# A change to a kernel

A Trainium2 kernel in raw Bass. Each change is traced through the code before it is run; then its result is given, and at the end why.

## The inputs

From the reference program:

~~~python
D_MODEL = 1024
BATCH = 1
SEQ = 256
DEPTH = 2
CHUNK = 64
Q_BLOCK = 128
N_MIXERS = 2
DIFF_HEADS = 8
DIFF_HEAD_DIM = D_MODEL // (2 * DIFF_HEADS)
SB_HEADS = 16
SB_HEAD_DIM = D_MODEL // SB_HEADS
N_GROUPS = 4
EXPERTS_PER_GROUP = 8
N_EXPERTS = N_GROUPS * EXPERTS_PER_GROUP
TOP_K = 2
EXPERT_HIDDEN = D_MODEL // 2
MOE_BLOCK = 128
RMS_EPS = 1e-6
SUBLN_EPS = 1e-5
CTX_LEN = 256
GRID_W = 64
F_GROUPS = 4
F_GROUP_DIM = D_MODEL // 16
F_WIDTH = F_GROUPS * F_GROUP_DIM
G_HEADS = 4
G_HEAD_DIM = D_MODEL // 16
G_WIDTH = G_HEADS * G_HEAD_DIM
CHUNK_2 = 128
A_HEADS = 8
A_NOPE = D_MODEL // 16
A_ROPE = D_MODEL // 32
A_V = D_MODEL // 16
A_QK = A_NOPE + A_ROPE
A_WIDTH = A_HEADS * A_V
Q_LORA = D_MODEL // 4
KV_LORA = D_MODEL // 8
MIX_WIDTH = F_WIDTH + G_WIDTH + A_WIDTH
IN_WIDTH = 2 * F_WIDTH + 3 * G_WIDTH + Q_LORA + KV_LORA + A_ROPE + A_WIDTH
ROPE_BASE = 10000.0
EPS = 1e-6
_drawn_inputs = setup_inputs
def setup_inputs(seed=0):
    out = dict(first_inputs(seed))
    for name, value in second_inputs(seed + 1).items():
        if name != "x":
            out[name + "_2"] = value
    return out
def setup_inputs(seed=0):
    import zlib
    import numpy as np
    out = dict(_drawn_inputs(seed))
    spreads = {}
    factors = {'norm1_g': 4.693,
     'norm2_g': 3.53,
     'diff_lambda_k1': 8.0,
     'diff_lambda_q2': 8.0,
     'diff_subln_g': 5.337,
     'router_group_b': 7.454,
     'router_expert_b': 5.4,
     'final_norm_g': 2.733,
     'ctx_2': 6.105,
     'b_mod_2': 6.091,
     'norm_g_2': 7.726,
     'g_ln_g_2': 8.0,
     'g_bs_2': 8.0,
     'q_a_g_2': 8.0,
     'w_uq_2': 2.834,
     'kv_a_g_2': 8.0,
     'q_norm_g_2': 8.0,
     'k_norm_g_2': 8.0}
    for name, (base, spread) in spreads.items():
        noise = np.random.default_rng([zlib.crc32(name.encode()), seed]).standard_normal(out[name].shape)
        drawn = base * np.exp(spread * noise) if base else spread * noise
        out[name] = __import__('jax').numpy.asarray(drawn.astype(out[name].dtype))
    for name, factor in factors.items():
        out[name] = (out[name] * factor).astype(out[name].dtype)
    return out
~~~

## The kernel

This version passes the check below. Parts that the changes do not touch are left out, as marked.

~~~python
from collections import namedtuple
from contextlib import ExitStack
import concourse.bass as bass
import numpy as np
from concourse import mybir
F32 = mybir.dt.float32
I32 = mybir.dt.int32
ALU = mybir.AluOpType
ACT = mybir.ActivationFunctionType
AX = mybir.AxisListType
P = 128
D = 1024
S = 256
TT = S // P
KT = D // P
HEADS_D = 8
HEADS_S = 16
HD = 64
NG, NE = 4, 8
NX = NG * NE
FH = 512
FK = FH // P
RING = 6
KEPT = 1
SLOT = KT * 512
NBIG = -1e30
A_HEADS, A_QK, A_NOPE, A_ROPE, A_V = 8, 96, 64, 32, 64
# ... lines 28 to 48 left out
CONST_COLS = (("ident", P), ("suffix", P), ("minus", P), ("ones", P), ("before", P), ("iota", P), ("iota_over", P), ("iota_end", SLOTS),
              ("dist0", P), ("dist1", S), ("strict", 3 * P), ("prio4", NG), ("prio8", NE), ("ebase", NX))
CONST_W = sum(w for _, w in CONST_COLS)
# ... lines 52 to 54 left out
def constants():
# ... lines 56 to 64 left out
    first = np.concatenate([np.asarray(parts[n], np.float32) for n, _ in CONST_COLS], 1)
# ... lines 66 to 80 left out
class Chain:
    def __init__(self, eng, sem):
        self.eng, self.sem, self.n = eng, sem, 0
    def __call__(self, ins):
        self.n += 1
        ins.then_inc(self.sem, 1)
        self.eng.wait_ge(self.sem, self.n)
def build(nc, a, out):
    ctx = ExitStack()
    sb = lambda name, shape, dt=F32: ctx.enter_context(nc.sbuf_tensor(name, shape, dt))
    sems = {}
    def sem(name):
        if name not in sems:
            sems[name] = ctx.enter_context(nc.semaphore(name))
        return sems[name]
    with ctx:
        program(nc, a, out, sb, sem, ctx)
def program(nc, a, out, sb, sem, ctx):
    ring = sb("ring", [P, RING, SLOT])
    cst = sb("cst", [P, CONST_W])
# ... lines 101 to 107 left out
    bank = [psum[:, i, :] for i in range(8)]
# ... lines 109 to 115 left out
    ident = C["ident"]
# ... lines 117 to 132 left out
    line = rows[:, 4, 512:1024]
# ... lines 134 to 150 left out
    def line_rows(k, n, c):
        return rows[32 * k + c:32 * (k + n - 1) + c + 1:32, 4, 512:1024]
    cond = small[:, 0:24].rearrange("p (c t) -> p c t", c=3)
# ... lines 154 to 157 left out
    col_set = [[small[:, at_ + 8 * k:at_ + 8 * k + 8] for k in range(3)] for at_ in (488, 368, 392, 416, 440, 464)]
# ... lines 159 to 161 left out
    hT = carve(KT, S)
# ... lines 163 to 175 left out
    lqk = carve(4, HD)
    o_sq = hf_[:, 4 * S:8 * S].rearrange("p (u e) -> p u e", u=8)
    sub_col = small[:, 96:97]
# ... lines 179 to 226 left out
    rt_free = y_turn_at + TT * D + S + cut.at
# ... lines 228 to 234 left out
    loads = ["diff_w_in"] * 6 + ["diff_w_out"] * 2, ["sb_w_in"] * 6 + ["sb_w_out"] * 2
    EARLY = (2, 1)
    Y0_AT = (4, 5, 6, 7, 8)
    L_BASE = [4, 12 + 3 * NX - EARLY[0]]
    M_BASE = [12, 20 + 3 * NX - EARLY[0]]
    def expert_item(l, e, j):
        return M_BASE[l] + 3 * e - min(e, EARLY[l]) + j + l * sum(at_ <= e for at_ in Y0_AT)
    def y0_item(k):
        return M_BASE[1] + 3 * Y0_AT[k] - EARLY[1] + k
    def early_down(l, e):
        if e:
# ... lines 246 to 252 stand in the diff
    SPLIT_AT = 7
    SPLIT = expert_item(1, SPLIT_AT, 0)
    def gu_bank(l, e):
        return bank[0 if l or e >= TAIL else e % 2]
    def down_bank(l, e):
        return 5 + (0 if l and e < TAIL else e % 2)
    def slot(n):
        return n % RING if n < SPLIT else (n - SPLIT) % (RING - KEPT)
    def turn_of(n):
        return sum(slot(m) == slot(n) for m in range(n))
    def loaded(eng, n):
        eng.wait_ge(sem(f"loaded{slot(n)}"), 16 * (turn_of(n) + (slot(n) >= 4)))
    def free(n):
# ... lines 266 to 273 stand in the diff
    TURN = ((4, 5, 6, 3), (4, 5, 6, 0))
    def pair_half(n0, t, half):
        lo, hi = sorted((slot(n0), slot(n0 + 1)))
        c = t * 512 + half * S
        return ring[:, lo:hi + 1:hi - lo, c:c + S]
    block = ctx.enter_context(nc.Block())
    SECTIONS = {"f": (0, 512), "gv": (512, 512), "gq": (1024, 512), "kv": (1536, 160), "a": (1696, 512)}
    ORDER = (("kv", "gq", "gv", "f", "a"), ("kv", "gq", "f", "gv", "a"), ("kv",), ("kv", "gq", "f", "gv", "a"))
    Y0_BANKS = (4, 7)
    class Cut2:
        def __init__(self, first, count):
            self.room, self.at = ring[:, first:first + count, :].rearrange("p r n -> p (r n)"), 0
# ... lines 286 to 330 left out
    space_y = Space(
        hT=turned_y.rearrange("p (t s) -> p t s", t=KT), q=rows[:, 0:2, :].rearrange("p a b -> p (a b)").rearrange("p (h s) -> p h s", h=A_HEADS),
# ... lines 333 to 338 left out
    space_x = Space(
        hT=h_x, q=q_x, cqT=cq_x, w_fm=w_fm, w_gs=w_gs, tok=[heads(scratch[:, 768 * k:768 * k + 768]) for k in range(2)], sqr=heads(scratch[:, 1536:2304]),
# ... lines 341 to 379 left out
    def bank_taken(eng, f):
        if f >= 2:
# ... lines 382 to 384 left out
            eng.wait_ge(sem(name), nth(name, p, n + 1))
# ... lines 386 to 395 left out
    def section(p, s_):
        w = SECTIONS[s_][1]
        at_ = WEIGHTS2.index((p, s_)) % 2 if p else slot(y0_item(ORDER[0].index(s_)))
# ... lines 399 to 421 left out
    def mix_weights(eng, p, name):
        eng.dma_start(space(p).w_fm, a["w_fmix_2"][p // 2].rearrange("(c p) n -> p c n", p=P)).then_inc(sem(name), 16)
        eng.dma_start(space(p).w_gs, a["g_ws_2"][p // 2].rearrange("h p q -> p h q")).then_inc(sem(name), 16)
    def small_weights(eng, l, name):
        put = lambda dst, src, s_: eng.dma_start(dst, src).then_inc(sem(s_), 16)
# ... lines 427 to 430 left out
        for t_, src in ((qa_g, "q_a_g_2"), (kva_g, "kv_a_g_2"), (qn_g, "q_norm_g_2"), (kn_g, "k_norm_g_2"),
                         (ln_g, "g_ln_g_2")):
            put(t_, a[src][l:l + 1, :].to_broadcast((P, a[src].shape[1])), name)
    def small_in(eng, p):
        eng.wait_ge(*((sem("small_in"), 192), (sem("small_x"), 32), (sem("pool_weights"), 128 + 160))[min(p, 2)])
# ... lines 436 to 438 left out
    def sp_second(sp):
        last = expert_item(1, NX - 1, 2)
        sp.wait_ge(free(last), turn_of(last) + 1)
        for r, (p, what) in enumerate(WEIGHTS2):
            if r >= 2:
                sp.wait_ge(*weights_used(r - 2))
            if isinstance(what, str):
                w, src = SECTIONS[what][1], w_in_part(p // 2, what)
            else:
                w, src = 512, a["w_out_2"][p // 2][:, what * 512:(what + 1) * 512].rearrange("(t p) n -> p t n", t=KT)
# ... lines 449 to 498 left out
    def gain2(dve, link, p):
        dve.wait_ge(sem("rows2_in"), 48 * (p + 1))
        if p % 2:
            gain, _, g_ = col_set[4 + p // 2]
# ... lines 503 to 520 left out
    def keep_warm(b, n):
        for _ in range(n):
            nc.tensor.matmul(bank[b][:, 0:S], ident, cst[:, 5 * P:7 * P], start=True, stop=True, skip_group_check=True)
    def turn_stream(pe, p, ts, banks, spare=0, idle=(0, 0)):
        for i in range(TT):
            keep_warm(spare, idle[i])
            pe.wait_ge(sem("h2"), nth("h2", p, i + 1))
            for t in ts:
                dst = bank[banks[(t - ts[0]) // 2]][:, (t % 2 * TT + i) * P:(t % 2 * TT + i + 1) * P]
                src = h2[p % 2][:, i, :]
# ... lines 531 to 533 left out
    def take_turned(act, copy, p, ts, banks):
        for t in ts[::2]:
            act.wait_ge(sem("h2T_mm"), nth("h2T_mm", p, t // 2 + 1))
            if p % 2:
                gain, shift, _ = col_set[4 + p // 2]
# ... lines 539 to 543 left out
    def fill_mm(mm, p, n, halves, b):
        s_, i = fills(p)[n]
# ... lines 546 to 557 left out
    def take_fill(act, link, copy, p, n, b):
        s_, i = fills(p)[n]
        act.wait_ge(sem("in_mm"), nth("in_mm", p, n + 1))
        c0, w = SECTIONS[s_]
        src = bank[b]
# ... lines 563 to 566 left out
        elif s_ in ("f", "gq"):
# ... lines 568 to 574 left out
        V = nc.vector
# ... lines 576 to 596 left out
    def c_norm(dve, link, p):
        V = nc.vector
# ... lines 599 to 601 left out
        part = rsc[:, 4 * s + (2 if p == 2 else 0):4 * s + 4]
# ... lines 603 to 616 left out
    def v_squares(dve, link, p):
        V = nc.vector
        g_, m_, r_ = v_views(p)
# ... lines 620 to 628 left out
    def v_root(act, p):
        part = lr[:, 8 * (p % 2):8 * (p % 2) + 8]
        act.wait_ge(sem("v_ss"), nth("v_ss", p, 1))
        nc.scalar.activation(part, part, ACT.Sqrt, scale=1.0 / HD, bias=small[:, 40:41]).then_inc(sem("v_rms"), 1)
    def v_norm(dve, link, p):
        V = nc.vector
        g_, _, r_ = v_views(p)
# ... lines 636 to 640 left out
    def act_steps(act, link, copy):
# ... lines 642 to 650 left out
        def take_unit(p, n):
            k, i = units(p)[n]
            t_ = space(p).tok[n % 2]
# ... lines 654 to 766 left out
    def dve_steps(dve, link):
        V = nc.vector
        def unit_squares(p, n):
            t_, sqr = space(p).tok[n % 2], space(p).sqr
# ... lines 771 to 774 left out
        def unit_norm(p, n):
            k, i = units(p)[n]
            t_ = space(p).tok[n % 2]
# ... lines 778 to 800 left out
        def spatial_gate(p):
            g_ = proj[p % 2]
            dve.wait_ge(sem("sg_mm"), nth("sg_mm", p, 1))
            for hd in range(4):
                u_ = g_[:, :, 512 + hd * HD:512 + (hd + 1) * HD]
                src = bank[space(p).sg][:, hd * P:(hd + 1) * P].rearrange("p (t e) -> p t e", t=TT)
# ... lines 807 to 845 left out
        V = nc.vector
# ... lines 847 to 912 left out
    def pe_steps(pe, mm):
        T = nc.tensor
# ... lines 915 to 1052 left out
    def pe_second(pe, mm):
        T = nc.tensor
        turn_c, unit_mm, unit_turn, front, attention = pe_steps(pe, mm)
        def in_half(p, n):
            f, first = n // 2, n % 2 == 0
# ... lines 1058 to 1063 left out
        def out_half(p, n):
            f, first = n // 2, n % 2 == 0
# ... lines 1066 to 1103 left out
        for n, js in enumerate(X1_IN):
# ... lines 1105 to 1115 left out
    def _(sp):
        def room(n):
            if n >= RING:
                sp.wait_ge(free(n), turn_of(n))
        def weight(l, n):
            room(L_BASE[l] + n)
            if l == 0 and n == 6:
                sp.wait_ge(sem("ada_used"), KT * 2 - 3)
            W = a[loads[l][n]][0]
            if n < 6:
# ... lines 1126 to 1141 stand in the diff
            sp.wait_ge(sem("ada_used"), KT * (LAST0, LAST1)[l])
            for e in range(EARLY[l]):
                w = a["expert_w_down"][l, e].rearrange("(t p) n -> p t n", p=P)
                if e:
                    sp.dma_start(work[:, 4096:6144].rearrange("p (t n) -> p t n", t=2), w[:, 0:2, :]).then_inc(sem("first_in1"), 16)
                    sp.dma_start(rows[:, 0:2, :], w[:, 2:4, :]).then_inc(sem("first_in1"), 16)
                else:
                    sp.dma_start(work[:, 2048 * l:2048 * l + 4096].rearrange("p (t n) -> p t n", t=FK), w).then_inc(sem("first_in0"), 16)
        def pieces(l, e, n0, pair):
            count, gate_at = (2, 6) if e < NX - 1 else (4, 2)
            for j in range(2):
                room(n0 + j)
            for q in range(count):
                for j, name in enumerate(pair):
                    w = a[name][l, e].rearrange("(p t) n -> p t n", p=P)
                    ts = slice(KT // count * q, KT // count * (q + 1))
                    done = sem(f"loaded{slot(n0 + j)}") if q == count - 1 else sem(f"first_in{gate_at + q}")
                    sp.dma_start(wslot(n0 + j, KT, 512)[:, ts, :], w[:, ts, :]).then_inc(done, 16)
            room(n0 + 2)
            w = a["expert_w_down"][l, e].rearrange("(t p) n -> p t n", p=P)
            for q in range(2):
                done = sem(f"loaded{slot(n0 + 2)}") if q else sem(f"first_in{(7, 5)[e - NX + 2]}")
                sp.dma_start(wdown(n0 + 2)[:, 2 * q:2 * q + 2, :], w[:, 2 * q:2 * q + 2, :]).then_inc(done, 16)
        def expert(l, e):
            if l and e in Y0_AT:
                k = Y0_AT.index(e)
                n, s_ = y0_item(k), ORDER[0][k]
                room(n)
                sp.dma_start(section(0, s_), w_in_part(0, s_)).then_inc(sem(f"loaded{slot(n)}"), 16)
# ... lines 1171 to 1175 left out
            for j, name in enumerate(pair):
                early(l, n0 + j)
                room(n0 + j)
                sp.dma_start(wslot(n0 + j, KT, 512), a[name][l, e].rearrange("(p t) n -> p t n", p=P)).then_inc(
                    sem(f"loaded{slot(n0 + j)}"), 16)
# ... lines 1181 to 1184 left out
            sp.dma_start(wdown(n0 + 2), a["expert_w_down"][l, e].rearrange("(t p) n -> p t n", p=P)).then_inc(
                sem(f"loaded{slot(n0 + 2)}"), 16)
        def overflow(l):
            last = expert_item(l, TAIL - 1, 2)
            for n in range(last - RING + l * KEPT + 1, last + 1):
                sp.wait_ge(free(n), turn_of(n) + 1)
            for e in range(NX):
                if e:
                    sp.wait_ge(sem(f"over_pe{l}"), 5 * NOVER * e)
                for n, name in enumerate(("expert_w_gate", "expert_w_up")):
                    sp.dma_start(wslot(n, KT, 512), a[name][l, e].rearrange("(p t) n -> p t n", p=P)).then_inc(sem(f"over_in{l}"), 16)
                sp.dma_start(wdown(2), a["expert_w_down"][l, e].rearrange("(t p) n -> p t n", p=P)).then_inc(sem(f"over_in{l}"), 16)
            sp.wait_ge(sem(f"over_pe{l}"), 5 * NOVER * NX)
        for l in range(2):
            for n in range(8):
                weight(l, n)
            if l == 0:
                sp.wait_ge(sem("ada_used"), KT * 3)
            for e in range(NX):
                if e == TAIL:
                    sp.wait_ge(sem("cnt"), EACH["cnt"] * l + 1)
# ... lines 1206 to 1211 left out
    def _(pool):
        def row_load(i, src, s_):
            pool.dma_start(rows[:, i, :], src).then_inc(sem(s_), 16)
        def ada_load(i):
# ... lines 1216 to 1218 left out
            for k, n, which, c in runs(g):
                src = a["ada_w"][which] if which < 2 else a["w_mod_2"][which - 2]
                pool.dma_start(ada_in[:, i % 3, 512 * k:512 * (k + n)],
                               src[:, c * 512:(c + n) * 512].rearrange("(p t) n -> p t n", t=KT)[:, t, :]).then_inc(sem(f"ada_in{i % 3}"), 16)
        def ada_bias(g):
            for c in conds_of(g):
                for k, n, which, c0 in runs(g):
                    src = a["ada_b"][which:which + 1] if which < 2 else a["b_mod_2"][which - 2:which - 1]
                    pool.dma_start(line_rows(k, n, c - conds_of(g)[0]),
                                   src[:, c0 * 512:(c0 + n) * 512].rearrange("a (k n) -> (a k) n", k=n)).then_inc(sem("ada_bias"), 16)
        def ada_store(g):
            pool.wait_ge(sem("ada_row"), g)
            for c in conds_of(g):
                for k, n, which, c0 in runs(g):
                    at_ = which * 6 * D if which < 2 else 12 * D + ((c - 1) * 2 + which - 2) * 3 * D
                    dst = modf[:, at_ + c0 * 512:at_ + (c0 + n) * 512].rearrange("o (k n) -> (o k) n", k=n)
                    pool.dma_start(dst, line_rows(k, n, c - conds_of(g)[0])).then_inc(sem("ada_out"), 16)
        def stored(g):
            pool.wait_ge(sem("ada_out"), line_count(g))
        def norm_load(n):
            l, half = n // 2, n % 2
            r = 6 * l + 3 * half
            pool.wait_ge(sem("h_done"), TT * n)
            for dst, src in zip(col_set[n], (mod[r + 1:r + 2, :], mod[r:r + 1, :], a["norm2_g" if half else "norm1_g"][l:l + 1, :])):
                pool.dma_start(dst, src.rearrange("a (p t) -> p (a t)", p=P)).then_inc(sem("norm_in"), 16)
        def gate2_load(l):
# ... lines 1245 to 1247 left out
            for k in range(2):
                pool.dma_start(gate2[k * SLOTS:(k + 1) * SLOTS, :], mod[r:r + 1, k * FH:(k + 1) * FH].to_broadcast(
                    (SLOTS, FH))).then_inc(sem("gate2_in"), 16)
        def router_load(l):
            pool.dma_start(r_w[:, :, 0:NG], a["router_group_w"][l].rearrange("(p t) n -> p t n", t=KT)).then_inc(sem("pool_weights"), 16)
            pool.dma_start(r_w[:, :, NG:], a["router_expert_w"][l].rearrange("(p t) n -> p t n", t=KT)).then_inc(sem("pool_weights"), 16)
            pool.dma_start(r_b[:, 0:NG], a["router_group_b"][l:l + 1, :].to_broadcast((P, NG))).then_inc(sem("pool_weights"), 16)
# ... lines 1255 to 1266 stand in the diff
                ada_load(i)
                g = i // 8
                if g > LAST0 * l and i % 8 == 2:
                    ada_store(g)
                if g > LAST0 * l and i % 8 == 4:
                    stored(g)
                    ada_bias(g + 1)
                    if g in (1, 5):
                        row_load(2, mod[6 * l + 2:6 * l + 3, :].to_broadcast((P, D)), "gate1_in")
                    if g in (2, 6):
                        norm_load(2 * l + 1)
# ... lines 1278 to 1283 stand in the diff
            if l == 0:
                ada_store(LAST0)
                stored(LAST0)
                norm_load(2)
                ada_bias(LAST0 + 1)
            else:
# ... lines 1290 to 1293 left out
                for n in range(SPLIT - RING, SPLIT):
                    if slot(n) >= RING - KEPT:
                        pool.wait_ge(free(n), turn_of(n) + 1)
# ... lines 1297 to 1303 left out
            if l:
                row_load(2, a["final_norm_g"].rearrange("(a n) -> a n", a=1).to_broadcast((P, D)), "norm_in")
# ... lines 1306 to 1339 left out
    def _(act):
        link = Chain(act, sem("act_step"))
        copy = lambda o_, i_: nc.scalar.activation(o_, i_, ACT.Copy)
        def square_norm(n):
            for t in range(TT):
                if n:
                    act.wait_ge(sem("x_done" if t else "x_half"), n)
                else:
                    act.wait_ge(sem("x_in"), 16)
                link(nc.scalar.activation(h[:, t, :], x[:, t, :], ACT.Square, accum_out=ss[:, t:t + 1]))
                act.wait_ge(sem("eps"), 1)
# ... lines 1351 to 1362 stand in the diff
            for t in range(TT):
                nc.scalar.activation(h[:, t, :].rearrange("p (k c) -> p k c", k=KT), x[:, t, :].rearrange("p (c k) -> p k c", k=KT),
                                     ACT.Copy, scale=rstd[:, t:t + 1]).then_inc(sem("h_done"), 1)
        def take_qkv(l):
            for i in range(12):
                act.wait_ge(sem("qkv_mm"), EACH["qkv_mm"] * l + i + 1)
                src = bank[i % 4][:]
                if i < 8:
                    dst = (qT, kT)[i // 4][:, 2 * (i % 4):2 * (i % 4) + 2, :]
                    ins = nc.scalar.activation(dst, src.rearrange("p (c s) -> p c s", c=2), ACT.Copy,
                                               scale=HD ** -0.5 if i < 4 else 1.0)
                else:
                    ins = copy(v[:, (i - 8) // 2, (i % 2) * 512:(i % 2 + 1) * 512], src)
# ... lines 1376 to 1397 left out
        def take_oT(l):
            for j in range(4):
                act.wait_ge(sem("oT_mm"), j + 1)
                nc.scalar.activation(oT[:, 2 * j:2 * j + 2, :], bank[j][:].rearrange("p (t s) -> p t s", t=2), ACT.Copy,
                                     scale=sub_col).then_inc(sem("oT"), 1)
        def take_gathered(l, c, b):
            act.wait_ge(sem("gat_mm"), EACH["gat_mm"] * l + c + 1)
            gain, shift, _ = col_set[2 * l + 1]
# ... lines 1406 to 1415 left out
        def overflow(l):
            o_pe, o_act_done = sem(f"over_pe{l}"), sem(f"over_act{l}")
            for step in range(NX * NOVER):
                act.wait_ge(o_pe, 5 * step + 1)
                copy(o_selT.rearrange("p t n -> p (t n)"), bank[2][:, 0:S]).then_inc(o_act_done, 1)
                gain, shift, _ = col_set[2 * l + 1]
# ... lines 1422 to 1429 left out
        def experts(l):
# ... lines 1431 to 1434 left out
            for e in range(NX):
# ... lines 1436 to 1447 left out
                if l and e in Y0_AT:
# ... lines 1449 to 1451 left out
                    act.sem_inc(free(y0_item(k)), 1)
# ... lines 1453 to 1457 left out
                act.sem_inc(free(n0), 1)
                act.sem_inc(free(n0 + 1), 1)
# ... lines 1460 to 1473 left out
        nc.scalar.activation(cond, cond, ACT.Silu).then_inc(sem("cond"), 1)
# ... lines 1475 to 1506 left out
    def _(dve):
        link = Chain(dve, sem("dve_step"))
        V = nc.vector
        def ada_take(g):
            dve.wait_ge(sem("ada_used"), KT * g)
            dve.wait_ge(sem("ada_bias"), line_count(g))
            V.tensor_tensor(line, bank[7], line, ALU.add).then_inc(sem("ada_row"), 1)
        def diag(n, t):
            dve.wait_ge(sem("rms"), TT * n + t + 1)
            link(V.reciprocal(rstd[:, t:t + 1], ss[:, t:t + 1]))
            V.tensor_scalar(h[:, t, :], x[:, t, :], rstd[:, t:t + 1], None, ALU.mult).then_inc(sem("h_done"), 1)
        def gain_cols(n):
            gain, _, g_ = col_set[n]
            dve.wait_ge(sem("norm_in"), 48 * n)
            link(V.scalar_tensor_tensor(gain, gain, 1.0, g_, ALU.add, ALU.mult))
        def ada_sum(g):
            for t in range(KT):
                i = KT * (g - 1) + t
                now, before = ada_in[:, i % 3, :], ada_in[:, (i - 1) % 3, :]
                dve.wait_ge(sem(f"ada_in{i % 3}"), in_count(i))
                if t:
                    dve.wait_ge(sem("ada_used"), i)
                    ins = V.scalar_tensor_tensor(now, now, cond[:, 0, t:t + 1], before, ALU.mult, ALU.add)
                else:
# ... lines 1531 to 1549 stand in the diff
            part = kT.rearrange("p a b -> p (a b)")[:, 0:KT * (NG + NX)].rearrange("p (t n) -> p t n", t=KT)
            gain_cols(2 * l + 1)
            dve.wait_ge(sem("pool_weights"), 64 * (l + 1))
            link(V.tensor_tensor(part, r_w, of_chunk(shift), ALU.mult))
            V.tensor_reduce(kT[:, 2, 0:NG + NX], part.rearrange("p t n -> p n t"), AX.X, ALU.add).then_inc(sem("r_bias"), 1)
            link(V.tensor_tensor(r_w, r_w, of_chunk(gain), ALU.mult))
            dve.wait_ge(sem("r_bias"), 2 * l + 2)
            link(V.tensor_tensor(r_b, r_b, bank[5][:, 0:NG + NX], ALU.add))
        def update_x(n, name, scr):
# ... lines 1559 to 1567 left out
            for j in range(4):
                dve.wait_ge(sem("hT_mm"), 4 * (n + 1) + j + 1)
# ... lines 1570 to 1572 left out
                V.tensor_copy(hT[:, 2 * j:2 * j + 2, :], bank[TURN[1][j]].rearrange("p (t s) -> p t s", t=2)).then_inc(
                    sem("hT_done"), 1)
# ... lines 1575 to 1660 left out
        def choose_tail(l, i):
# ... lines 1662 to 1667 left out
            V.tensor_tensor(w_, w_, share[:, :, e:e + 1].unsqueeze(3).to_broadcast((P, TT, 2, LIST)), ALU.mult).then_inc(
# ... lines 1669 to 1747 left out
        V.memset(bank[7], 0.0).then_inc(sem("line_zero"), 1)
        link(V.memset(small[:, 40:41], 1e-6))
        V.memset(small[:, 41:42], 1e-5).then_inc(sem("eps"), 1)
        dve.wait_ge(sem("cond"), 1)
        first_norm()
        for l in range(2):
# ... lines 1754 to 1756 left out
            if l == 0:
                dve.wait_ge(sem("lam_in"), 16 * 5)
                link(V.tensor_tensor(lqk[:, 0:4:2, :], lqk[:, 0:4:2, :], lqk[:, 1:4:2, :], ALU.mult))
                V.tensor_reduce(lvec[:, 0:2], lqk[:, 0:4:2, :], AX.X, ALU.add).then_inc(sem("lam_dot"), 1)
# ... lines 1761 to 1772 left out
                for j in range(4):
                    o4 = o.rearrange("p t (h e) -> p t h e", h=HEADS_D)[:, :, 2 * j:2 * j + 2, :]
                    r4 = small[:, 80:96].rearrange("p (t h) -> p t h", t=TT)[:, :, 2 * j:2 * j + 2]
                    V.tensor_tensor(o4, o4, r4.unsqueeze(3).to_broadcast((P, TT, 2, P)), ALU.mult).then_inc(sem("sub_done"), 1)
# ... lines 1777 to 1811 left out
    def _(pe):
        T = nc.tensor
        def mm(out_, lhsT, rhs, start, stop):
            return T.matmul(out_, lhsT, rhs, start=start, stop=stop, skip_group_check=True)
        def ada_item(i):
# ... lines 1817 to 1830 stand in the diff
            ins.then_inc(sem("ada_used"), 1)
        def transpose_h(n):
            for tile in range(TT):
                if tile and n:
                    keep_warm((1, 2, 1)[n - 1], (8, 2, 8)[n - 1])
                if n % 2:
                    pe.wait_ge(sem("x_done" if tile else "x_half"), n)
                else:
                    pe.wait_ge(sem("h_done"), TT * n + tile + 1)
                for t in range(KT):
                    dst = bank[TURN[n % 2][t // 2]][:, (t % 2 * TT + tile) * P:(t % 2 * TT + tile + 1) * P]
                    src = (x if n % 2 else h)[:, tile, :]
# ... lines 1843 to 1848 stand in the diff
                n = b + (i // 2 if i < 8 else 4 + i % 2)
                if i < 10:
                    loaded(pe, n)
# ... lines 1852 to 1864 stand in the diff
                        pe.sem_inc(sem("qkv_mm"), 1)
                    else:
                        ins.then_inc(sem("qkv_mm"), 1)
                else:
                    tile = (i - 8) // 2
                    for t in range(KT):
                        ins = mm(bank[i % 4][:], hT[:, t, tile * P:(tile + 1) * P], w[:, t, :], t == 0, t == KT - 1)
                    if tile:
                        ins.then_inc(free(n), 1)
                        pe.wait_ge(free(n), turn_of(n) + 1)
# ... lines 1875 to 1879 left out
        def projection(l):
            b = L_BASE[l]
            for hf in range(2):
                loaded(pe, b + 6 + hf)
            for i in range(4):
                tile, hf = i // 2, i % 2
                w = wslot(b + 6 + hf, KT, 512)
# ... lines 1887 to 1892 left out
            for hf in range(2):
                pe.wait_ge(sem("proj_mm"), EACH["proj_mm"] * l + 4)
                pe.sem_inc(free(b + 6 + hf), 1)
# ... lines 1896 to 1940 left out
        def stick_attention():
            pe.wait_ge(sem("qkv"), 24)
            for k in range(HEADS_S + 2):
                if k < HEADS_S:
# ... lines 1945 to 1949 left out
                    mm(b[:, S:384], kT[lo:lo + HD, c, P:S], qT[lo:lo + HD, c, P:S], False, True).then_inc(sem("s_z"), 1)
# ... lines 1951 to 1957 left out
                if k >= 2:
# ... lines 1959 to 1966 left out
                    mm(b[lo:lo + HD, P:S], v[:, 1, hd], sb_a[:, j % 2, S:384], False, True).then_inc(sem("s_pv"), 1)
# ... lines 1968 to 1972 left out
        def router(l):
            pe.wait_ge(sem("pool_weights"), 64 * (l + 1))
            for tile in range(TT):
                for t in range(KT):
                    if tile == 0 and t % 2 == 0:
                        pe.wait_ge(sem("hT_done"), HT_AT[2 * l + 1] + t // 2 + 1)
# ... lines 1979 to 1991 left out
            pe.wait_ge(sem("h_done"), TT * (2 * l + 2))
# ... lines 1993 to 2007 left out
            return ins
        def gate_piece(l, e, n0):
            count, at_ = (2, 6) if e < NX - 1 else (4, 2)
            def wait(t):
                if t == KT - KT // count:
# ... lines 2013 to 2024 stand in the diff
        def turn(src):
            for j in range(2):
                ins = T.transpose(bank[2][:, j * P:(j + 1) * P], src[:, j * P:(j + 1) * P], ident)
            return ins
        def down(n, src, b, early=None, piece=None):
            w = early or [wdown(n)[:, t, :] for t in range(FK)]
            for t in range(FK):
                if piece:
                    piece(t)
                for k in range(2):
                    ins = mm(bank[b][k * SLOTS:(k + 1) * SLOTS, :], src[:, t % 2, t // 2 * SLOTS:(t // 2 + 1) * SLOTS],
                             w[t][:, k * 512:(k + 1) * 512], t == 0, t == FK - 1)
            return ins
        def overflow(l):
            o_pe, o_act_done, o_dve = (sem(f"over_{n_}{l}") for n_ in ("pe", "act", "dve"))
            pe.wait_ge(sem("out_ev"), EACH["out_ev"] * l + TAIL)
            for step in range(NX * NOVER):
# ... lines 2042 to 2044 left out
                for tile in range(TT):
                    T.transpose(bank[2][:, tile * P:(tile + 1) * P], o_sel[:, tile].rearrange("p k n -> p (k n)"), ident)
# ... lines 2047 to 2081 left out
        def experts(l):
            front, attention = pe_steps(pe, mm)[3:]
            for e in range(NX):
# ... lines 2085 to 2128 left out
                elif e < NX - 2:
                    loaded(pe, n0 + 2)
                pe.wait_ge(sem("hidT"), EACH["hidT"] * l + e + 1)
                if l and 0 < e <= TAIL:
                    pe.wait_ge(sem("out_ev"), EACH["out_ev"] * l + e)
                elif e >= 2:
                    pe.wait_ge(sem("out_ev"), EACH["out_ev"] * l + e - 1)
                ins = down(n0 + 2, hidT, down_bank(l, e), early_down(l, e) if e < EARLY[l] else None,
# ... lines 2137 to 2160 stand in the diff
                transpose_h(2)
            qkv(l)
            (diff_attention, stick_attention)[l]()
            projection(l)
            for i in (28, 29, 30) if l == 0 else (62, 63):
                ada_item(i)
# ... lines 2167 to 2170 left out
NAMES = (
    "x", "c", "norm1_g", "norm2_g", "ada_w", "ada_b", "diff_w_in", "diff_w_out", "diff_lambda_q1", "diff_lambda_k1",
    "diff_lambda_q2", "diff_lambda_k2", "diff_subln_g", "sb_w_in", "sb_w_out", "router_group_w", "router_group_b",
# ... lines 2174 to 2188 left out
~~~

## The check

Each version is built for the chip and then run in the instruction-level simulator with its race detector on. The run must end, and the outputs must be finite and agree with the reference within bounds. A version can fail by a data race, a semaphore race, a deadlock, NaN or inf, wrong values, a read of memory that it has not written, or a refusal by the build. The simulator fills memory that was never written with NaN and refuses most reads of bytes that still belong to an earlier tile.

## Change 1, to the kernel above

~~~diff
--- before.py
+++ after.py
@@ -246,7 +246,7 @@
             return [work[:, 4096:5120], work[:, 5120:6144], rows[:, 0, :], rows[:, 1, :]]
         return [work[:, 2048 * l + 1024 * t:2048 * l + 1024 * (t + 1)] for t in range(FK)]
     def early_in(eng, l, e):
-        eng.wait_ge(*((sem("first_in1"), 48) if e else (sem("first_in0"), 16 * (l + 2))))
+        eng.wait_ge(*((sem("first_in1"), 64) if e else (sem("first_in0"), 16 * (l + 3))))
     def down_done(eng, l, e):
         down = expert_item(l, e, 2)
         eng.wait_ge(*((sem("early_used"), EARLY[0] * l + e + 1) if e < EARLY[l] else (free(down), turn_of(down) + 1)))
@@ -266,8 +266,9 @@
         return sem(f"used{slot(n)}")
     def wslot(n, rows_, cols):
         return ring[:, slot(n), :].rearrange("p (t n) -> p t n", t=rows_)[:, :, 0:cols] if cols else None
-    def first_in(t):
-        return ring[:, t // 2, t % 2 * 2048:(t % 2 + 1) * 2048]
+    def first_in(a_, q):
+        return ring[:, 2 * a_ + q // 2, q % 2 * 2048:(q % 2 + 1) * 2048]
+    FIRST_TURN = (4, 5, 6, 4)
     def wdown(n):
         return ring[:, slot(n), :].rearrange("p (t n) -> p t n", t=FK)
     OVER_BANKS = (1, 3, 4, 6)
@@ -1126,16 +1127,24 @@
                 src = W[:, n * 512:(n + 1) * 512].rearrange("(p t) n -> p t n" if l else "(t p) n -> p t n", t=KT)
             else:
                 src = W[:, (n - 6) * 512:(n - 5) * 512].rearrange("(t p) n -> p t n", t=KT)
-            sp.dma_start(wslot(L_BASE[l] + n, KT, 512), src).then_inc(sem(f"loaded{slot(L_BASE[l] + n)}"), 16)
+            rest = slice(4 if l == 0 and n < 2 else 0, KT)
+            sp.dma_start(wslot(L_BASE[l] + n, KT, 512)[:, rest, :], src[:, rest, :]).then_inc(sem(f"loaded{slot(L_BASE[l] + n)}"), 16)
         for k, name in enumerate(("c", "c_2", "c_ctx_2")):
             src = a[name] if len(a[name].shape) == 2 else a[name].rearrange("(a n) -> a n", a=1)
             sp.dma_start(cond[:, k, :], src.rearrange("a (p t) -> p (a t)", p=P)).then_inc(sem("cond_in"), 16)
-        first = a["ada_w"][0][:, 0:2048].rearrange("(p t) n -> p t n", t=KT)
-        for t in range(KT):
-            sp.dma_start(first_in(t), first[:, t, :]).then_inc(sem(f"first_in{t}"), 16)
-            if t == 2:
-                sp.dma_start(cst[:], a["consts"]).then_inc(sem("consts"), 16)
-                sp.dma_start(x[:], a["x"][0].rearrange("(t p) d -> p t d", p=P)).then_inc(sem("x_in"), 16)
+        first = a["ada_w"][0][:, 0:2048].rearrange("(p t) (s a n) -> p t s a n", t=KT, s=2, a=2)
+        sp.dma_start(x[:], a["x"][0].rearrange("(t p) d -> p t d", p=P)).then_inc(sem("x_in"), 16)
+        for a_ in range(2):
+            for q in range(4):
+                for t in range(2):
+                    sp.dma_start(first_in(a_, q)[:, t * 1024:(t + 1) * 1024].rearrange("p (s n) -> p s n", s=2),
+                                 first[:, 2 * q + t, :, a_, :]).then_inc(sem(f"first_in{4 * a_ + q}"), 16)
+                if a_ == 0 and q == 1:
+                    sp.dma_start(cst[:], a["consts"]).then_inc(sem("consts"), 16)
+            if a_ == 0:
+                for n in range(2):
+                    w = a["diff_w_in"][0][:, n * 512:(n + 1) * 512].rearrange("(t p) n -> p t n", t=KT)
+                    sp.dma_start(wslot(L_BASE[0] + n, KT, 512)[:, 0:4, :], w[:, 0:4, :]).then_inc(sem("w_first"), 16)
         def early(l, n):
             if n != M_BASE[l] + RING:
                 return
@@ -1255,12 +1264,12 @@
             pool.dma_start(r_b[:, NG:NG + NX], a["router_expert_b"][l:l + 1].rearrange("a g e -> a (g e)")
                            .to_broadcast((P, NX))).then_inc(sem("pool_weights"), 16)
         pool.wait_ge(sem("line_zero"), 1)
-        pool.dma_start(line_rows(0, 4, 0), a["ada_b"][0:1, 0:2048].rearrange("a (k n) -> (a k) n", k=4)).then_inc(sem("first_bias"), 16)
-        pool.dma_start(line_rows(0, 2, 1), a["norm1_g"][0:1, :].rearrange("a (k n) -> (a k) n", k=2)).then_inc(sem("first_bias"), 16)
-        for k, name in enumerate(("diff_lambda_q1", "diff_lambda_k1", "diff_lambda_q2", "diff_lambda_k2")):
-            pool.dma_start(lqk[:, k, :], a[name][0:1, :].to_broadcast((P, HD))).then_inc(sem("lam_in"), 16)
-        pool.dma_start(sub_col, a["diff_subln_g"][0:1, :].rearrange("a p -> p a")).then_inc(sem("lam_in"), 16)
-        pool.wait_ge(sem("first_mm"), 1)
+        for s_ in range(2):
+            pool.dma_start(line_rows(2 * s_, 2, 0).rearrange("k (a j) -> k a j", a=2),
+                           a["ada_b"][0:1, s_ * D:(s_ + 1) * D].rearrange("o (a k j) -> (o k) a j", a=2, k=2)).then_inc(sem("first_bias"), 16)
+        pool.dma_start(line_rows(0, 2, 1).rearrange("k (a j) -> k a j", a=2),
+                       a["norm1_g"][0:1, :].rearrange("o (a k j) -> (o k) a j", a=2, k=2)).then_inc(sem("first_bias"), 16)
+        pool.wait_ge(sem("first_mm"), 2)
         ada_bias(1)
         for l in range(2):
             for i in range(8 * LAST0) if l == 0 else range(8 * LAST0 + 3, 8 * LAST1):
@@ -1278,6 +1287,10 @@
                         gate2_load(l)
                 if i == 2:
                     router_load(0)
+                if i == 8:
+                    for k, name in enumerate(("diff_lambda_q1", "diff_lambda_k1", "diff_lambda_q2", "diff_lambda_k2")):
+                        pool.dma_start(lqk[:, k, :], a[name][0:1, :].to_broadcast((P, HD))).then_inc(sem("lam_in"), 16)
+                    pool.dma_start(sub_col, a["diff_subln_g"][0:1, :].rearrange("a p -> p a")).then_inc(sem("lam_in"), 16)
                 if i == 8 * LAST0 + 6:
                     pool.wait_ge(sem("logits"), 1)
                     router_load(1)
@@ -1351,12 +1364,12 @@
                 nc.scalar.activation(ss[:, t:t + 1], ss[:, t:t + 1], ACT.Sqrt, scale=1.0 / D, bias=small[:, 40:41]).then_inc(sem("rms"), 1)
         def take_hT(n):
             gain, shift, _ = col_set[n]
-            if n == 0:
-                act.wait_ge(sem("first_line"), 2)
             for t in range(KT):
+                if n == 0 and t % 4 == 0:
+                    act.wait_ge(sem("first_line"), 2 + t // 2)
                 if t % 2 == 0:
                     act.wait_ge(sem("hT_mm"), 4 * n + t // 2 + 1)
-                nc.scalar.activation(hT[:, t, :], bank[TURN[0][t // 2]][:, t % 2 * S:(t % 2 + 1) * S], ACT.Identity,
+                nc.scalar.activation(hT[:, t, :], bank[(TURN[0] if n else FIRST_TURN)[t // 2]][:, t % 2 * S:(t % 2 + 1) * S], ACT.Identity,
                                      scale=gain[:, t:t + 1], bias=shift[:, t:t + 1]).then_inc(sem("hT_done"), 1)
         def scale_rows(n):
             act.wait_ge(sem("hT_done"), HT_AT[n] + 4)
@@ -1531,19 +1544,21 @@
                     ins = V.tensor_scalar(now, now, cond[:, 0, t:t + 1], None, ALU.mult)
                 ins.then_inc(sem("ada_used" if t < KT - 1 else "ada_sum"), 1)
         def first_norm():
-            dve.wait_ge(sem("consts"), 16)
             for t in range(TT):
                 diag(0, t)
-            dve.wait_ge(free(3), 1)
-            dve.wait_ge(sem("first_bias"), 32)
-            V.tensor_tensor(line, bank[7], line, ALU.add).then_inc(sem("first_line"), 1)
-            dve.wait_ge(sem("first_mm"), 1)
-            turned = bank[2].rearrange("p (i k r) -> p i k r", i=4, k=4)
-            by_row = lambda t_: t_.rearrange("p (k i) -> p i k", k=2)
-            gain, shift, g_ = col_set[0]
-            link(V.tensor_copy(by_row(g_), turned[:, :, 0:2, 1]))
-            link(V.scalar_tensor_tensor(by_row(gain), turned[:, :, 2:4, 0], 1.0, by_row(g_), ALU.add, ALU.mult))
-            V.tensor_copy(by_row(shift), turned[:, :, 0:2, 0]).then_inc(sem("first_line"), 1)
+            dve.wait_ge(sem("consts"), 16)
+            dve.wait_ge(sem("first_bias"), 48)
+            for a_ in range(2):
+                part = slice(a_ * S, (a_ + 1) * S)
+                dve.wait_ge(free(2 * a_ + 1), 1)
+                V.tensor_tensor(line[:, part], bank[7][:, part], line[:, part], ALU.add).then_inc(sem("first_line"), 1)
+                dve.wait_ge(sem("first_mm"), a_ + 1)
+                turned = bank[(3, 5)[a_]][:, 0:S].rearrange("p (i k r) -> p i k r", i=2, k=4)
+                by_row = lambda t_: t_[:, 4 * a_:4 * a_ + 4].rearrange("p (k i) -> p i k", k=2)
+                gain, shift, g_ = (by_row(t_) for t_ in col_set[0])
+                link(V.tensor_copy(g_, turned[:, :, 0:2, 1]))
+                link(V.scalar_tensor_tensor(gain, turned[:, :, 2:4, 0], 1.0, g_, ALU.add, ALU.mult))
+                V.tensor_copy(shift, turned[:, :, 0:2, 0]).then_inc(sem("first_line"), 1)
         def router_prep(l):
             gain, shift, _ = col_set[2 * l + 1]
             of_chunk = lambda c_: c_.unsqueeze(2).to_broadcast((P, KT, NG + NX))
@@ -1817,14 +1832,14 @@
             g, t, cs = group_of(i), i % KT, conds_of(group_of(i))
             if g in SUMMED:
                 pe.wait_ge(sem("ada_sum"), SUMMED.index(g) + 1)
-                pe.wait_ge(*((sem("ada_row"), g - 1) if g > 1 else (sem("first_line"), 1)))
+                pe.wait_ge(*((sem("ada_row"), g - 1) if g > 1 else (sem("first_line"), 3)))
                 for k in range(4):
                     ins = mm(bank[7][32 * k:32 * k + 1, :], C["ones"][:, 0:1], ada_in[:, i % 3, 512 * k:512 * (k + 1)], True, True)
                 ins.then_inc(sem("ada_used"), 1)
                 return
             pe.wait_ge(sem(f"ada_in{i % 3}"), in_count(i))
             if t == 0:
-                pe.wait_ge(*((sem("ada_row"), g - 1) if g > 1 else (sem("first_line"), 1)))
+                pe.wait_ge(sem("ada_row"), g - 1)
             for k in range(4):
                 ins = mm(bank[7][32 * k:32 * k + len(cs), :], cond[:, cs[0]:cs[-1] + 1, t], ada_in[:, i % 3, 512 * k:512 * (k + 1)],
                          t == 0, t == KT - 1)
@@ -1843,6 +1858,58 @@
                     ins = T.transpose(dst, src[:, t:D:KT] if n else src[:, t * P:(t + 1) * P], ident)
                     if tile and t % 2:
                         ins.then_inc(sem("hT_mm"), 1)
+        def first_product(a_, ts):
+            for t in ts:
+                if t % 2 == 0:
+                    pe.wait_ge(sem(f"first_in{4 * a_ + t // 2}"), 32)
+                for k in range(4):
+                    ins = mm(bank[7][32 * k:32 * k + 1, a_ * S:(a_ + 1) * S], cond[:, 0, t:t + 1],
+                             first_in(a_, t // 2)[:, t % 2 * 1024 + k * S:t % 2 * 1024 + (k + 1) * S], t == 0, t == KT - 1)
+                if t % 4 == 3:
+                    ins.then_inc(free(2 * a_ + t // 4), 1)
+        def first_turn(ts):
+            for t in ts:
+                for tile in range(TT):
+                    ins = T.transpose(bank[FIRST_TURN[t // 2]][:, (t % 2 * TT + tile) * P:(t % 2 * TT + tile + 1) * P],
+                                      h[:, tile, t * P:(t + 1) * P], ident)
+                if t % 2:
+                    ins.then_inc(sem("hT_mm"), 1)
+        def first_cols(a_):
+            pe.wait_ge(sem("first_line"), 2 * a_ + 1)
+            for i in range(2):
+                ins = T.transpose(bank[(3, 5)[a_]][:, i * P:(i + 1) * P], line[:, a_ * S + i * P:a_ * S + (i + 1) * P], ident)
+            ins.then_inc(sem("first_mm"), 1)
+        def qkv_part(i, ts):
+            w = wslot(L_BASE[0] + i // 2, KT, 512)
+            for c in range(2):
+                for t in ts:
+                    if i == 0 and c == 0:
+                        pe.wait_ge(sem("hT_done"), t + 1)
+                    col = (i % 2) * 256 + c * P
+                    ins = mm(bank[i][:, c * S:(c + 1) * S], w[:, t, col:col + P], hT[:, t, :], t == 0 and c == 0, t == KT - 1)
+            return ins
+        def head():
+            pe.wait_ge(sem("cond"), 1)
+            pe.wait_ge(sem("line_zero"), 1)
+            first_product(0, range(0, 4))
+            pe.wait_ge(sem("consts"), 16)
+            pe.wait_ge(sem("h_done"), TT)
+            first_turn(range(0, 6))
+            first_product(0, range(4, 6))
+            keep_warm(0, 2)
+            first_product(0, range(6, KT))
+            first_cols(0)
+            keep_warm(0, 5)
+            for i in range(4):
+                if i % 2 == 0:
+                    pe.wait_ge(sem("w_first"), 16 * (i // 2 + 1))
+                qkv_part(i, range(0, 4))
+                if i == 0:
+                    first_turn(range(6, KT))
+                elif i == 1:
+                    first_product(1, range(0, KT))
+                elif i == 2:
+                    first_cols(1)
         def qkv(l):
             b = L_BASE[l]
             for i in range(12):
@@ -1852,13 +1919,16 @@
                 if i >= 4:
                     pe.wait_ge(sem("qkv"), EACH["qkv"] * l + i - 3)
                 w = wslot(n, KT, 512)
-                if i < 8:
+                if i < 4 and l == 0:
+                    ins = qkv_part(i, range(4, KT))
+                elif i < 8:
                     for c in range(2):
                         for t in range(KT):
                             col = (i % 2) * 256 + c * P
                             if i == 0 and c == 0:
                                 pe.wait_ge(sem("hT_done"), HT_AT[2 * l] + t + 1)
                             ins = mm(bank[i % 4][:, c * S:(c + 1) * S], w[:, t, col:col + P], hT[:, t, :], t == 0, t == KT - 1)
+                if i < 8:
                     if i % 2:
                         ins.then_inc(free(n), 1)
                         pe.wait_ge(free(n), turn_of(n) + 1)
@@ -2013,12 +2083,12 @@
                     loaded(pe, n0)
                     loaded(pe, n0 + 1)
                 elif t % (KT // count) == 0:
-                    pe.wait_ge(sem(f"first_in{at_ + t * count // KT}"), 16 + 32 * (l + 1))
+                    pe.wait_ge(sem(f"first_in{at_ + t * count // KT}"), 32 * (l + 2))
             return wait
         def down_piece(l, e, n0):
             def wait(t):
                 if t == 0:
-                    pe.wait_ge(sem(f"first_in{(7, 5)[e - NX + 2]}"), 16 + 16 * (l + 1))
+                    pe.wait_ge(sem(f"first_in{(7, 5)[e - NX + 2]}"), 16 * (l + 3))
                 if t == 2:
                     loaded(pe, n0 + 2)
             return wait
@@ -2137,24 +2207,7 @@
                            down_piece(l, e, n0) if e >= NX - 2 else None)
                 ins.then_inc(sem("early_used") if e < EARLY[l] else free(n0 + 2), 1)
             scatter(l, NX - 1)
-        pe.wait_ge(sem("consts"), 16)
-        pe.wait_ge(sem("cond"), 1)
-        pe.wait_ge(sem("line_zero"), 1)
-        for t in range(KT):
-            pe.wait_ge(sem(f"first_in{t}"), 16)
-            for k in range(4):
-                ins = mm(bank[7][32 * k:32 * k + 1, :], cond[:, 0, t:t + 1], first_in(t)[:, 512 * k:512 * (k + 1)], t == 0, t == KT - 1)
-            if t % 2:
-                ins.then_inc(free(t // 2), 1)
-            if t == 5:
-                transpose_h(0)
-            elif 1 < t < KT - 1:
-                keep_warm(0, 2)
-        pe.wait_ge(sem("first_line"), 1)
-        for i in range(4):
-            ins = T.transpose(bank[2][:, i * P:(i + 1) * P], line[:, i * P:(i + 1) * P], ident)
-        ins.then_inc(sem("first_mm"), 1)
-        keep_warm(0, 5)
+        head()
         for l in range(2):
             if l:
                 keep_warm(2, 9)
~~~

### Trace

1. Hunks in order.
 - `early_in`: constants on `first_in0`/`first_in1` rise.
 - `first_in(a_, q)`: ring slots 0..3 re-cut. `FIRST_TURN = (4, 5, 6, 4)` names PSUM banks.
 - SP: `weight` loads only chunks 4..7 for items 4 and 5. `x`, the ada halves, `cst` and two half weights (on the new `w_first`) are reordered.
 - Pool: bias and gain rows in a new layout, `first_bias` total 48, `first_mm` wait 2. The `lam_in` loads move to i == 8.
 - ACT `take_hT`: `first_line` 2, then 4, with the `FIRST_TURN` banks.
 - DVE `first_norm`: two halves, reading banks 7, 3 and 5.
 - PE: `ada_item` waits, the new `head()` and helpers, split `qkv`, constants in `gate_piece` and `down_piece`. The old opening is removed.

2. The `first_in` totals. Each of the eight semaphores now gets 2 x 16 = 32.
 - `early_in`, e=1: 32 + 32 = 64. For e=0, l=0: 32 + 16 = 48; l=1: 64. These equal `16 * (l + 3)`.
 - `gate_piece`: 32 + 32(l+1) = `32 * (l + 2)`.
 - `down_piece`: 32 + 16(l+1) = `16 * (l + 3)`.
 - `first_product` waits for 32, which is both DMAs complete. All agree.

3. Ring use. `first_in(0,q)` lies in slots 0, 0, 1, 1 and `first_in(1,q)` in 2, 2, 3, 3. The increment `free(2 * a_ + t // 4)` falls at t=3 and t=7, so used0..used3 each get one. Item 6 (slot 0) has `turn_of` 1, and `room` waits for 1 after the last product read of that slot. Items 4 and 5 use fresh slots 4 and 5, and the rest load posts 16 on `loaded4`/`loaded5`, which `loaded` expects as 16*(0+1).

4. Does the new layout keep values? Source columns are (s, a, n=512). In `first_product`, k picks s = k//2 and the 256-column half k%2, written to bank 7 row 32k, columns a*256. Bias rows 2s+k hold index a*512 + k*256 + j, the same map. `first_cols` turns column i*128+p, so t = 4a + 2k + i. That is `t_[:, 4 * a_:4 * a_ + 4]` viewed as "(k i)". The norm gain sits in row 32k+1, where bank 7 still holds the memset zero. Rows 2:4 are the scale rows. The map is right.

5. PSUM accumulation. In bank 7, group a=0 is closed before group a=1 starts; its start clears bits, not data, and DVE has already read columns 0:256, since `first_cols(0)` waits `first_line` 1. In `qkv_part`, start is only at t=0, c=0. For c=1 the bits are clear, so t=0 overwrites, and t=1..3 accumulate. Chunks 4..7 add later in `qkv(0)`. Between them PE touches banks 4, 7 and 5 only, so banks 0..3 keep their partial sums.

6. Bank reuse.
 - Bank 4 receives t=0,1 and then t=6,7. PE reaches `first_turn(range(6, KT))` after `hT_done` 4 in `qkv_part(0)`, so ACT has read t=0..3.
 - Bank 5 holds t=2,3 and then `first_cols(1)`: covered by the same wait.
 - Bank 3 is read by DVE for half 0. `qkv_part(3)` writes it after `hT_done` 1, which needed `first_line` 2, posted after those reads.
 - Bank 0 receives `keep_warm` and then products on the same engine.
 - While ACT reads banks 6 and 4 for t=4..7 it has seen `first_line` 4, and PE works in banks 0..3.

7. Progress. `first_line` counts: add 1, shift 2, add 3, shift 4. ACT waits 2 and 4; PE waits 1 and 3. `first_cols(1)` needs used3 from `first_product(1)`, issued earlier on PE without waiting on ACT's t=4. SP has no wait in the opening. No cycle appears. Pool rewrites `line` in `ada_bias(1)` only after `first_mm` 2, which follows both adds and both transposes.

8. Does moving `lam_in` stall DVE? DVE waits for 80. Pool issues these loads at i=8, after `ada_load(8)`, whose wait is left out. Items 0..6 of group 1 are presumably consumed by `ada_sum(1)` on DVE, whose call is not printed. If it precedes the lambda wait, the count suffices. The printed lines do not show a cycle, nor who else uses the bytes of `lqk`.

9. DVE `first_norm` drops the consts wait before `diag`. `diag` reads only x, ss and rstd, guarded by `rms`. PE takes `consts` before the first use of `ident`, and `first_bias` is waited at its full 3 x 16. Both close.

10. `w_first`. SP issues, for n = 0 and 1 back to back, `sp.dma_start(wslot(L_BASE[0] + n, KT, 512)[:, 0:4, :], ...).then_inc(sem("w_first"), 16)`. SP waits for nothing between them. PE then does `pe.wait_ge(sem("w_first"), 16 * (i // 2 + 1))`: 16 at i=0 and 32 at i=2. Can increments of the second DMA help meet the first wait? The Trainium skill's DMA page says the semaphore counts up to 16 engines finishing separately, that completion is not FIFO per issuing engine, and that two in-flight DMAs sharing one semaphore let an earlier threshold pass early. With 15 engines done for n=0 and one already done for n=1, the value is 16 while slot 4 still lacks an engine's share. `qkv_part(0)` then reads slot 4 chunks 0..3.

11. Does anything else order the n=0 DMA before that read? PE has waited for `first_in0..3`, `consts`, `cond`, `h_done` and `first_line`, all tied to other transfers. The later `loaded(pe, 4)` covers chunks 4..7 and comes after. `hT_done` speaks of ACT and of what ACT had waited for, and `w_first` is not part of that. So the 16 threshold is the only guard for slot 4, and it is ambiguous. The 32 wait at i=2 is the full total and sound. Other multi-DMA waits here (`first_in` 32, `first_bias` 48, `lam_in` 80) take full totals, so this one stands alone.

12. Weighing. Layout, counts, bank reuse and accumulation hold. The fault is the intermediate wait on `w_first`, which increments of two unordered DMAs can meet; it holds on every run as a matter of ordering, whatever the timing. A detector should name it as a semaphore race, with a data race on slot 4 as the alternative naming. A pass remains possible if the checker treats one queue's completions as ordered. The forecast is a semaphore race.

Verdict before the run: it fails with a semaphore race (chance of passing: 23 in 100).

### Result

The version failed with a semaphore race.

~~~text
SemaphoreRace: PE (I-11671) waits for semaphore $107 w_first >= 16, which can be met by SP (I-65) (incremented it to 16) and also by SP (I-66) (incremented it to 32): on hardware the wait may pass after either.
~~~

## Trying a fix

Step 10 found it: PE's `w_first >= 16` at `i == 0` can be met by SP I-65 or I-66, the `n = 0` and `n = 1` loads. Only the full 32 identifies both; a separate semaphore would exceed what the build can allocate.

~~~diff
--- before.py
+++ after.py
@@ -1902,6 +1902,6 @@
             keep_warm(0, 5)
             for i in range(4):
-                if i % 2 == 0:
-                    pe.wait_ge(sem("w_first"), 16 * (i // 2 + 1))
+                if i == 0:
+                    pe.wait_ge(sem("w_first"), 32)
                 qkv_part(i, range(0, 4))
                 if i == 0:
~~~

`w_first` receives 2 x 16 = 32 in all, so the single wait at `i == 0` passes only once slots 4 and 5 both hold chunks 0..3, before `qkv_part(0)` and so before `qkv_part(2)`. SP issues both loads without waiting for PE, so no cycle arises, and no semaphore is added. The first product then also waits for slot 5. A fault the first one hid, likely around the moved `lam_in` loads, remains the main risk. Chance of passing: 80 in 100.

The patched version passed the check.

The pass confirms that one full wait of 32 covers slots 4 and 5; the patched version was not run on a chip. It cures the fault and keeps the split loads. It gives up letting `qkv_part(0)` start before slot 5's half has landed. No printed line shows how many semaphores the build allows, so the try's claim about a separate one cannot be checked there. No hunk was tested alone.

## Why change 1 failed

The rule comes from the Trainium skill's page "DMA: Bandwidth & Descriptors": the engines of one DMA finish independently, and two DMAs in flight on one semaphore can meet an earlier threshold early. Only the sum of both is unambiguous. Before the change, items 4 and 5 were loaded whole, each on its own semaphore, `loaded4` or `loaded5`, and `loaded(pe, n)` stood before the reads.

The fault is real on a chip too: the same page reports stale reads on trn2, in one test program, from two DMAs in flight on one semaphore. Here that would give wrong products when timing is unlucky.

The trace in hindsight. The forecast was right, by the real cause. Step 10 decided it by counting 16 against two unordered DMAs; step 11 showed that no other wait covers slot 4.

Step 11's "take full totals" holds only for the increments that can be in flight at the wait, not for the whole program: `first_in0` is waited at 32 in `first_product` but goes on to 48 and 64 in `early_in`. Its 32 is safe because SP issues the later loads after `sp.wait_ge(sem("ada_used"), KT * (LAST0, LAST1)[l])`, and that count is not reached without PE's own increments of `ada_used` in `ada_item`, which come after its wait for 32 in `head()`. An increment that a wait did not count is safe when it is ordered after that wait.

Step 8 rested on left-out lines and a guess ("presumably consumed"). The patched version passes with the moved `lam_in` loads, which settles that doubt for the simulator only.

To carry over. When a change puts two or more DMAs on one semaphore with no wait between their issues, check that each wait meant to cover one of them counts the increments of all of them, not only the first DMA's share.
